# A change to a kernel

A Trainium2 kernel in Tile for eight cores. Each change is traced through the code before it is run; then its result is given, and at the end why.

## The inputs

From the reference program:

~~~python
D_MODEL = 2048
BATCH = 1
SEQ = 256
DEPTH = 1
GRID_W = 64
NA_HEAD_DIM = 64
NA_WIDTH = D_MODEL // 2
NA_HEADS = NA_WIDTH // NA_HEAD_DIM
NA_WIN_ROWS = 8
NA_WIN_COLS = 16
HG_KEY_DIM = 128
HG_VAL_DIM = 128
HG_WIDTH = D_MODEL // 2
HG_HEADS = HG_WIDTH // HG_VAL_DIM
HG_KEY_WIDTH = HG_HEADS * HG_KEY_DIM
HG_CHUNK = 64
N_BRANCHES = 2
NORM_EPS = 1e-6
IN_COLS = 4 * NA_WIDTH + 3 * HG_KEY_WIDTH + 2 * HG_WIDTH + N_BRANCHES * D_MODEL
kernel_name = "hybrid_natten_hgrn2_gated_merge_encoder"
_drawn_inputs = setup_float32
def setup_float32(seed: int = 0) -> dict:
    key = jax.random.key(0)
    ks = jax.random.split(key, 11)
    f32 = jnp.float32
    nrm = lambda k, s: jax.random.normal(k, s, f32)
    x = nrm(ks[0], (BATCH, SEQ, D_MODEL))
    norm_pre_w = 1.0 + 0.02 * nrm(ks[1], (DEPTH, D_MODEL))
    w_in = nrm(ks[2], (DEPTH, D_MODEL, IN_COLS)) * D_MODEL ** -0.5
    b_gate = 0.02 * nrm(ks[3], (DEPTH, N_BRANCHES * D_MODEL))
    na_rel_bias = 0.1 * nrm(ks[4], (DEPTH, NA_HEADS, 2 * NA_WIN_ROWS - 1, 2 * NA_WIN_COLS - 1))
    hg_lb_logits = 0.5 * nrm(ks[5], (DEPTH + 1, 2, HG_KEY_WIDTH))
    hg_norm_w = 1.0 + 0.02 * nrm(ks[6], (DEPTH, HG_WIDTH))
    w_branch = nrm(ks[7], (DEPTH, NA_WIDTH + HG_WIDTH, D_MODEL)) * NA_WIDTH ** -0.5
    w_out = nrm(ks[8], (DEPTH, D_MODEL, D_MODEL)) * D_MODEL ** -0.5
    norm_post_w = 1.0 + 0.02 * nrm(ks[9], (DEPTH, D_MODEL))
    return {"x": x, "norm_pre_w": norm_pre_w, "w_in": w_in, "b_gate": b_gate,
            "na_rel_bias": na_rel_bias, "hg_lb_logits": hg_lb_logits, "hg_norm_w": hg_norm_w,
            "w_branch": w_branch, "w_out": w_out, "norm_post_w": norm_post_w}
def setup_float32(seed=0):
    import zlib
    import numpy as np
    out = dict(_drawn_inputs(seed))
    spreads = {}
    factors = {'b_gate': 8.0, 'na_rel_bias': 12.269, 'hg_norm_w': 11.446, 'norm_post_w': 11.275}
    for name, (base, spread) in spreads.items():
        noise = np.random.default_rng([zlib.crc32(name.encode()), seed]).standard_normal(out[name].shape)
        drawn = base * np.exp(spread * noise) if base else spread * noise
        out[name] = __import__('jax').numpy.asarray(drawn.astype(out[name].dtype))
    for name, factor in factors.items():
        out[name] = (out[name] * factor).astype(out[name].dtype)
    return out
def setup_inputs():
    return {k: jnp.asarray(v).astype(jnp.bfloat16) for k, v in setup_float32(0).items()}
~~~

## The kernel

This version passes the check below. Lines that stand in the diff are not repeated here, as marked.

~~~python
import concourse.bass as bass
import concourse.tile as tile
from concourse import mybir
BF = mybir.dt.bfloat16
F32 = mybir.dt.float32
I8 = mybir.dt.int8
ACT = mybir.ActivationFunctionType
ALU = mybir.AluOpType
AX = mybir.AxisListType
GROUP = [list(range(8))]
ALL8 = ("core_a", "core_b", "hbm")
T = 256
# ... lines 13 to 18 stand in the diff
        "hg_lb_logits": (None, None, ALL8),
        "hg_norm_w": (None, ALL8),
        "w_branch": (None, None, ALL8),
        "w_out": (None, None, ALL8),
        "norm_post_w": (None, ALL8),
    }
def kernel(tc, ins, outs):
    nc = tc.nc
    V, S, G, PE, SP = nc.vector, nc.scalar, nc.gpsimd, nc.tensor, nc.sync
    x, w_in = ins["x"], ins["w_in"]
    out = outs[0]
    with tc.tile_pool(name="sb", bufs=1) as sb, tc.tile_pool(
        name="wk", bufs=2
    ) as wk, tc.tile_pool(name="ps", bufs=8, space=bass.MemoryType.PSUM) as ps:
        def bank(dt=F32):
# ... lines 34 to 83 stand in the diff
        S.dma_start(out=hnw[:], in_=ins["hg_norm_w"][0, :].rearrange("(p o) -> p o", o=1))
        bg = sb.tile([128, 4], BF, name="bg")
        apid = S.partition_id()
        for b in range(2):
            S.dma_start(
                out=bg[:, 2 * b : 2 * b + 2],
# ... lines 90 to 97 stand in the diff
            for h in range(2):
                G.dma_start(
                    out=nb[(r % 2) * 64 : (r % 2) * 64 + 64, r // 2, h, :, :],
                    in_=bass.AP(tensor=rpb, offset=h * 465 + (7 - r) * 31 - 48, ap=[[1, 64], [31, 4], [1, 64]]),
                )
# ... lines 103 to 126 stand in the diff
            G.memset(m_[:], 1)
            for b in range(4):
                blk = m_[32 * b : 32 * b + 32, :, :, :]
                G.affine_select(out=blk, in_=blk, pattern=[[0, 2], [16 * sgn, 2], [sgn, 16]], compare_op=ALU.is_ge, fill=0.0, base=0, channel_multiplier=-sgn)
                if sgn == 1:
# ... lines 132 to 143 stand in the diff
        S.activation(out=dl[:], in_=dl[:], func=ACT.Exp)
# ... lines 145 to 167 stand in the diff
                    V.tensor_scalar(out=xT[:, k, :], in0=pt[:, kk * T : (kk + 1) * T], scalar1=npwf[:, k : k + 1], scalar2=None, op0=ALU.mult)
                else:
# ... lines 170 to 413 stand in the diff
~~~

## The check

Each version is built for the chip and then run in the instruction-level simulator with its race detector on. The run must end, and the outputs must be finite and agree with the reference within bounds. A version can fail by a data race, a semaphore race, a deadlock, NaN or inf, wrong values, a read of memory that it has not written, or a refusal by the build. The simulator fills memory that was never written with NaN and refuses most reads of bytes that still belong to an earlier tile. Tile gives a tile its slot at its first write; tiles of one tag take their slots in the order in which the code first writes them, while other ready work may be reordered; a deadlock over slots is found when the kernel is built. The race detector takes semaphore waits and drains, with what follows from them, as order. Queue order serves between TensorE's matmuls and transposes, except in the row-tile case below; on another engine it does not order a compute instruction's write after an earlier compute instruction's read, whatever the distance. It also counts as data races, when nothing orders them, two engines on one PSUM bank and 32-partition quadrant, reads included; two matmuls from different row tiles of one tiling mode into one bank and quadrant; and two Pool instructions in which different Q7 cores both read or both write the same 16 partitions, the cores being counted from each operand's start partition. A wait on an engine's compute instruction covers its earlier compute instructions. Most reads of SBUF or PSUM bytes last written under another tensor's name are refused, padding included.

## Change 1, to the kernel above

~~~diff
--- before.py
+++ after.py
@@ -13,6 +13,7 @@
 D = 2048
 KC = 16
 EPS = 1e-6
+CLAMP = -40.0
 def input_shard_spec():
     return {
         "na_rel_bias": (None, ALL8, None, None),
@@ -34,50 +35,52 @@
             return ps.tile([128, 512 if dt == F32 else 1024], dt, name="bank", tag="bank")
         epst = sb.tile([128, 1], F32, name="epst")
         G.memset(epst[:], EPS)
+        one1 = sb.tile([128, 1], F32, name="one1")
+        G.memset(one1[:], 1.0)
         def rsqrt(dst, src, scale):
             S.activation(out=dst, in_=src, func=ACT.Ln, scale=scale, bias=epst[:, 0:1])
             S.activation(out=dst, in_=dst, func=ACT.Exp, scale=-0.5)
+        def sigmoid_clamped(dst, zc):
+            S.activation(out=dst, in_=zc, func=ACT.Exp, scale=-1.0)
+            S.activation(out=dst, in_=dst, func=ACT.Ln, bias=one1[:, 0:1])
+            S.activation(out=dst, in_=dst, func=ACT.Exp, scale=-1.0)
         S.preload_act_table_set("natural_log_exp_and_others")
         pid = SP.partition_id()
-        xs = sb.tile([128, 2, D], BF, name="xs")
+        xs = [sb.tile([128, D], BF, name=f"xs{tt}") for tt in range(2)]
         for tt in range(2):
-            SP.dma_start(out=xs[:, tt, :], in_=x[0, tt * 128 : (tt + 1) * 128, :])
+            SP.dma_start(out=xs[tt][:], in_=x[0, tt * 128 : (tt + 1) * 128, :])
         npw = sb.tile([128, KC], BF, name="npw")
         S.dma_start(out=npw[:], in_=ins["norm_pre_w"][0, :].rearrange("(k p) -> p k", p=128))
         def load_cols(name, base, n, parts=2):
-            t = sb.tile([128, KC, n], BF, name=name)
+            t = [sb.tile([128, KC // parts, n], BF, name=f"{name}{h}") for h in range(parts)]
             step = KC // parts
             for h in range(parts):
                 SP.dma_start(
-                    out=t[:, h * step : (h + 1) * step, :],
+                    out=t[h][:],
                     in_=w_in[0, h * step * 128 : (h + 1) * step * 128, bass.ds(pid * n + base, n)].rearrange(
                         "(k p) c -> p k c", p=128
                     ),
                 )
-            return t
+            return lambda k: t[k // step][:, k % step, :]
+        def load_full(name, src, parts=2):
+            t = [sb.tile([128, KC // parts, 256], BF, name=f"{name}{h}") for h in range(parts)]
+            step = KC // parts
+            for h in range(parts):
+                SP.dma_start(out=t[h][:], in_=src[0, h * step * 128 : (h + 1) * step * 128, :].rearrange("(k p) c -> p k c", p=128))
+            return lambda k: t[k // step][:, k % step, :]
         w_ff = load_cols("w_ff", 5120, 128)
         w_fb = load_cols("w_fb", 6144, 128)
         w_hq = load_cols("w_hq", 4096, 128)
         w_hi = load_cols("w_hi", 7168, 128)
-        w_hz = load_cols("w_hz", 8192, 128)
         w_k = load_cols("w_k", 1024, 128)
         w_q = load_cols("w_q", 0, 128)
         w_v = load_cols("w_v", 2048, 128)
+        w_hz = load_cols("w_hz", 8192, 128)
         w_z = load_cols("w_z", 3072, 128)
         w_ga = load_cols("w_ga", 9216, 256)
+        wb = load_full("wb", ins["w_branch"])
         w_gb = load_cols("w_gb", 9216 + 2048, 256)
-        wb = sb.tile([128, KC, 256], BF, name="wb")
-        wo = sb.tile([128, KC, 256], BF, name="wo")
-        for h in range(2):
-            SP.dma_start(
-                out=wb[:, h * 8 : h * 8 + 8, :],
-                in_=ins["w_branch"][0, h * 1024 : (h + 1) * 1024, :].rearrange("(k p) c -> p k c", p=128),
-            )
-        for h in range(2):
-            SP.dma_start(
-                out=wo[:, h * 8 : h * 8 + 8, :],
-                in_=ins["w_out"][0, h * 1024 : (h + 1) * 1024, :].rearrange("(k p) c -> p k c", p=128),
-            )
+        wo = load_full("wo", ins["w_out"])
         lbl = sb.tile([128, 2, 2], BF, name="lbl")
         S.dma_start(out=lbl[:], in_=ins["hg_lb_logits"][:, :, :].rearrange("l d p -> p l d"))
         hnw = sb.tile([128, 1], BF, name="hnw")
@@ -90,8 +93,7 @@
                 in_=ins["b_gate"][0, bass.ds(apid * 256 + 2048 * b, 256)].rearrange("(c p) -> p c", p=128),
             )
         wpost = sb.tile([128, 256], BF, name="wpost")
-        S.dma_start(out=wpost[:], in_=ins["norm_post_w"][0:1, :].partition_broadcast(128) if False else bass.AP(
-            tensor=ins["norm_post_w"], offset=0, ap=[[0, 128], [1, 256]]))
+        S.dma_start(out=wpost[:], in_=bass.AP(tensor=ins["norm_post_w"], offset=0, ap=[[0, 128], [1, 256]]))
         nb = sb.tile([128, 2, 2, 4, 64], BF, name="nb")
         rpb = ins["na_rel_bias"]
         for r in range(4):
@@ -103,24 +105,14 @@
         ident = sb.tile([128, 128], BF, name="ident")
         G.memset(ident[:], 1.0)
         G.affine_select(out=ident[:], in_=ident[:], pattern=[[-1, 128]], compare_op=ALU.is_equal, fill=0.0, base=0, channel_multiplier=1)
-        flip = sb.tile([128, 128], BF, name="flip")
-        G.memset(flip[:], 0.0)
-        for p0 in (0, 64):
-            G.memset(flip[p0 : p0 + 64, p0 : p0 + 64], 1.0)
-            G.affine_select(out=flip[p0 : p0 + 64, p0 : p0 + 64], in_=flip[p0 : p0 + 64, p0 : p0 + 64], pattern=[[1, 64]], compare_op=ALU.is_equal, fill=0.0, base=-63, channel_multiplier=1)
         ones = sb.tile([128, 128], BF, name="ones")
         G.memset(ones[:], 1.0)
-        onesf = sb.tile([128, 2, T], F32, name="onesf")
-        G.memset(onesf[:], 1.0)
-        for half in range(2):
-            p0 = half * 64
-            for qt in range(2):
-                G.affine_select(
-                    out=nb[p0 : p0 + 64, qt, :, :, 0:48], in_=nb[p0 : p0 + 64, qt, :, :, 0:48],
-                    pattern=[[0, 2], [0, 4], [1, 48]], compare_op=ALU.is_ge, fill=-1e30, base=-55, channel_multiplier=1)
-                G.affine_select(
-                    out=nb[p0 : p0 + 64, qt, :, :, 16:64], in_=nb[p0 : p0 + 64, qt, :, :, 16:64],
-                    pattern=[[0, 2], [0, 4], [-1, 48]], compare_op=ALU.is_ge, fill=-1e30, base=54, channel_multiplier=-1)
+        z16 = sb.tile([128, 2, 2, T], BF, name="z16")
+        G.memset(z16[:], 0.0)
+        lf1 = sb.tile([128, 2, 32], F32, name="lf1")
+        lf2 = sb.tile([128, 2, 32], F32, name="lf2")
+        G.memset(lf1[:], 0.0)
+        G.memset(lf2[:], 0.0)
         mf = sb.tile([128, 2, 2, 16], I8, name="mf")
         mb = sb.tile([128, 2, 2, 16], I8, name="mb")
         for m_, sgn in ((mf, 1), (mb, -1)):
@@ -132,12 +124,26 @@
                     G.affine_select(out=blk, in_=blk, pattern=[[0, 2], [-16, 2], [0, 16]], compare_op=ALU.is_ge, fill=0.0, base=0, channel_multiplier=1)
                 else:
                     G.affine_select(out=blk, in_=blk, pattern=[[0, 2], [16, 2], [0, 16]], compare_op=ALU.is_ge, fill=0.0, base=15, channel_multiplier=-1)
+        flip = sb.tile([128, 128], BF, name="flip")
+        G.memset(flip[:], 0.0)
+        for p0 in (0, 64):
+            G.memset(flip[p0 : p0 + 64, p0 : p0 + 64], 1.0)
+            G.affine_select(out=flip[p0 : p0 + 64, p0 : p0 + 64], in_=flip[p0 : p0 + 64, p0 : p0 + 64], pattern=[[1, 64]], compare_op=ALU.is_equal, fill=0.0, base=-63, channel_multiplier=1)
+        for half in range(2):
+            p0 = half * 64
+            for qt in range(2):
+                G.affine_select(
+                    out=nb[p0 : p0 + 64, qt, :, :, 0:48], in_=nb[p0 : p0 + 64, qt, :, :, 0:48],
+                    pattern=[[0, 2], [0, 4], [1, 48]], compare_op=ALU.is_ge, fill=-1e30, base=-55, channel_multiplier=1)
+                G.affine_select(
+                    out=nb[p0 : p0 + 64, qt, :, :, 16:64], in_=nb[p0 : p0 + 64, qt, :, :, 16:64],
+                    pattern=[[0, 2], [0, 4], [-1, 48]], compare_op=ALU.is_ge, fill=-1e30, base=54, channel_multiplier=-1)
         npwf = sb.tile([128, KC], F32, name="npwf")
         V.tensor_copy(npwf[:], npw[:])
         hnwf = sb.tile([128, 1], F32, name="hnwf")
         V.tensor_copy(hnwf[:], hnw[:])
-        nbg = sb.tile([128, 4], F32, name="nbg")
-        V.tensor_scalar(out=nbg[:], in0=bg[:], scalar1=-1.0, scalar2=None, op0=ALU.mult)
+        bgf = sb.tile([128, 4], F32, name="bgf")
+        V.tensor_copy(bgf[:], bg[:])
         dl = sb.tile([128, 2, 2], F32, name="dl")
         V.tensor_tensor(out=dl[:, 0, :], in0=lbl[:, 1, :], in1=lbl[:, 0, :], op=ALU.subtract)
         V.tensor_tensor(out=dl[:, 1, :], in0=lbl[:, 0, :], in1=lbl[:, 1, :], op=ALU.subtract)
@@ -145,23 +151,26 @@
         lb2 = sb.tile([128, 2, 2], F32, name="lb2")
         V.tensor_scalar(out=lb2[:], in0=dl[:], scalar1=1.0, scalar2=None, op0=ALU.add)
         V.reciprocal(out=lb2[:], in_=lb2[:])
-        nolb = sb.tile([128, 2], F32, name="nolb")
-        V.tensor_scalar(out=nolb[:], in0=lb2[:, 1, :], scalar1=-1.0, scalar2=None, op0=ALU.mult)
+        lnol = sb.tile([128, 2], F32, name="lnol")
+        S.activation(out=lnol[:], in_=lb2[:, 1, :], func=ACT.Ln)
         xT = sb.tile([128, KC, T], BF, name="xT")
-        xn = sb.tile([128, 2, D], BF, name="xn")
-        ss = sb.tile([128, 2], F32, name="ss")
+        ss = sb.tile([128, 2, 2], F32, name="ss")
         rs = sb.tile([128, 2], F32, name="rs")
+        xn = [sb.tile([128, D], BF, name=f"xn{tt}") for tt in range(2)]
         for tt in range(2):
-            junk = wk.tile([128, D], BF, name="junk")
-            S.activation(out=junk[:], in_=xs[:, tt, :], func=ACT.Square, accum_out=ss[:, tt : tt + 1])
-            rsqrt(rs[:, tt : tt + 1], ss[:, tt : tt + 1], 1.0 / D)
-            V.tensor_scalar(out=xn[:, tt, :], in0=xs[:, tt, :], scalar1=rs[:, tt : tt + 1], scalar2=None, op0=ALU.mult)
+            junk = wk.tile([128, D // 2], BF, name="junk")
+            S.activation(out=junk[:], in_=xs[tt][:, 0:1024], func=ACT.Square, accum_out=ss[:, tt, 0:1])
+            junkv = wk.tile([128, D // 2], BF, name="junkv")
+            V.scalar_tensor_tensor(out=junkv[:], in0=xs[tt][:, 1024:2048], scalar=1.0, in1=xs[tt][:, 1024:2048], op0=ALU.mult, op1=ALU.mult, accum_out=ss[:, tt, 1:2])
+            V.tensor_tensor(out=rs[:, tt : tt + 1], in0=ss[:, tt, 0:1], in1=ss[:, tt, 1:2], op=ALU.add)
+            rsqrt(rs[:, tt : tt + 1], rs[:, tt : tt + 1], 1.0 / D)
+            V.tensor_scalar(out=xn[tt][:], in0=xs[tt][:], scalar1=rs[:, tt : tt + 1], scalar2=None, op0=ALU.mult)
         for k4 in range(4):
             pt = bank(BF)
             for kk in range(4):
                 k = k4 * 4 + kk
                 for tt in range(2):
-                    PE.transpose(pt[:, kk * T + tt * 128 : kk * T + tt * 128 + 128], xn[:, tt, k * 128 : (k + 1) * 128], ident[:])
+                    PE.transpose(pt[:, kk * T + tt * 128 : kk * T + tt * 128 + 128], xn[tt][:, k * 128 : (k + 1) * 128], ident[:])
             for kk in range(4):
                 k = k4 * 4 + kk
                 if kk % 2 == 0:
@@ -170,244 +179,238 @@
                     S.activation(out=xT[:, k, :], in_=pt[:, kk * T : (kk + 1) * T], func=ACT.Copy, scale=npwf[:, k : k + 1])
         def projT(dst, w, c0=0):
             for k in range(KC):
-                PE.matmul(dst, lhsT=w[:, k, c0 : c0 + 128], rhs=xT[:, k, :], start=(k == 0), stop=(k == KC - 1))
+                PE.matmul(dst, lhsT=w(k)[:, c0 : c0 + 128], rhs=xT[:, k, :], start=(k == 0), stop=(k == KC - 1))
         def proj(dst, w):
             for tt in range(2):
                 for k in range(KC):
-                    PE.matmul(dst[:, tt * 128 : tt * 128 + 128], lhsT=xT[:, k, tt * 128 : tt * 128 + 128], rhs=w[:, k, :], start=(k == 0), stop=(k == KC - 1))
-        def silu_from(dst, zps, scale_ap=None):
-            e = wk.tile([128, T], F32, name="silu_e")
-            S.activation(out=e[:], in_=zps, func=ACT.Exp, scale=-1.0)
-            V.tensor_scalar(out=e[:], in0=e[:], scalar1=1.0, scalar2=None, op0=ALU.add)
-            V.reciprocal(out=e[:], in_=e[:])
-            V.tensor_tensor(out=dst, in0=zps, in1=e[:], op=ALU.mult)
-            if scale_ap is not None:
-                G.tensor_scalar(out=dst, in0=dst, scalar1=scale_ap, scalar2=None, op0=ALU.mult)
-        pf = bank()
-        projT(pf[:, 0:T], w_ff)
-        projT(pf[:, T : 2 * T], w_fb)
-        u = sb.tile([128, 2, T], F32, name="u")
-        S.activation(out=u[:], in_=pf[:], func=ACT.Exp, scale=-1.0)
-        V.tensor_scalar(out=u[:], in0=u[:], scalar1=1.0, scalar2=None, op0=ALU.add)
-        V.reciprocal(out=u[:], in_=u[:])
-        lf = sb.tile([128, 2, T], F32, name="lf")
-        qk = sb.tile([128, 3, T], F32, name="qk")
-        for d in range(2):
-            S.activation(out=lf[:, d, :], in_=u[:, d, :], func=ACT.Ln, scale=lb2[:, 1, d : d + 1], bias=lb2[:, 0, d : d + 1])
-            G.tensor_scalar(out=qk[:, 2 * d, :], in0=u[:, d, :], scalar1=nolb[:, d : d + 1], scalar2=lb2[:, 1, d : d + 1], op0=ALU.mult, op1=ALU.add)
-        Z = sb.tile([128, 520], F32, name="Z")
-        V.memset(Z[:, 0:1], 0.0)
-        V.tensor_tensor_scan(out=Z[:, 1:513], data0=onesf[:].rearrange("p a b -> p (a b)"), data1=lf[:].rearrange("p a b -> p (a b)"), initial=0.0, op0=ALU.mult, op1=ALU.add)
-        pq = bank()
-        projT(pq[:, 0:T], w_hq)
-        V.tensor_copy(qk[:, 1, :], pq[:, 0:T])
-        zt = Z[:]
-        def zap(off, dims):
-            return bass.AP(tensor=zt.tensor, offset=zt.offset + off, ap=[list(zt.ap[0])] + dims)
-        lvl = {}
-        for B in (128, 64, 32, 16):
-            nblk = T // (2 * B)
-            dv = wk.tile([128, 2, T], F32, name="dv")
-            for d in range(2):
+                    PE.matmul(dst[:, tt * 128 : tt * 128 + 128], lhsT=xT[:, k, tt * 128 : tt * 128 + 128], rhs=w(k), start=(k == 0), stop=(k == KC - 1))
+        oE = [sb.tile([128, 8, 2, 128], BF, name=f"oE{tt}") for tt in range(2)]
+        yE = [sb.tile([128, 8, 2, 128], BF, name=f"yE{tt}") for tt in range(2)]
+        zE = [sb.tile([128, 8, 260], BF, name=f"zE{tt}") for tt in range(2)]
+        with tc.collective(replica_groups=GROUP, shared_outs=[t[:] for t in oE + yE + zE], sems=6) as cc:
+            def gather(i, dst, src, pat):
+                inc = cc.remote_dma_broadcast_einops(dst, src, remote_sem=cc.sems[i], repeat=pat)
+                cc.wait_inc(cc.sems[i], inc, acquire=[dst])
+            qk = sb.tile([128, 3, T], F32, name="qk")
+            ZW = 264
+            Z = sb.tile([128, 2, ZW], F32, name="Z")
+            V.memset(Z[:, :, 0:1], 0.0)
+            for d, w in enumerate((w_ff, w_fb)):
+                pf = bank()
+                projT(pf[:, 0:T], w)
+                fl = wk.tile([128, T], F32, name="fl")
+                V.tensor_scalar(out=fl[:], in0=pf[:, 0:T], scalar1=CLAMP, scalar2=None, op0=ALU.max)
+                e = wk.tile([128, T], F32, name="e")
+                S.activation(out=e[:], in_=fl[:], func=ACT.Exp, scale=-1.0)
+                l1 = wk.tile([128, T], F32, name="l1")
+                S.activation(out=l1[:], in_=e[:], func=ACT.Ln, bias=one1[:, 0:1])
+                l2 = wk.tile([128, T], F32, name="l2")
+                S.activation(out=l2[:], in_=e[:], func=ACT.Ln, scale=lb2[:, 0, d : d + 1], bias=one1[:, 0:1])
+                V.tensor_tensor_scan(out=Z[:, d, 1 : 1 + T], data0=l2[:], data1=l1[:], initial=0.0, op0=ALU.add, op1=ALU.subtract)
+                G.tensor_tensor(out=fl[:], in0=fl[:], in1=l1[:], op=ALU.add)
+                S.activation(out=qk[:, 2 * d, :], in_=fl[:], func=ACT.Exp, scale=-1.0, bias=lnol[:, d : d + 1])
+            pq = bank()
+            projT(pq[:, 0:T], w_hq)
+            V.tensor_copy(qk[:, 1, :], pq[:, 0:T])
+            zt = Z[:]
+            def zap(off, dims):
+                return bass.AP(tensor=zt.tensor, offset=zt.offset + off, ap=[list(zt.ap[0])] + dims)
+            def rel(dst, blk, ref):
+                n = T // blk
                 V.tensor_tensor(
-                    out=dv[:, d, :].rearrange("p (n b) -> p n b", b=2 * B),
-                    in0=zap(1 + 255 * d, [[2 * B, nblk], [1, 2 * B]]),
-                    in1=zap(256 * d + B, [[2 * B, nblk], [0, 2 * B]]),
+                    out=dst.rearrange("p d (n b) -> p d n b", b=blk),
+                    in0=zap(1, [[ZW - 1, 2], [blk, n], [1, blk]]),
+                    in1=zap(ref, [[ZW, 2], [blk, n], [0, blk]]),
                     op=ALU.subtract)
-            dvv = dv[:].rearrange("p d (n h b) -> p (d n) h b", h=2, b=B)
-            S.activation(out=dvv[:, :, 0, :], in_=dvv[:, :, 0, :], func=ACT.Exp, scale=-1.0)
-            S.activation(out=dvv[:, :, 1, :], in_=dvv[:, :, 1, :], func=ACT.Exp, scale=1.0)
-            L = sb.tile([128, 2, T], BF, name=f"L{B}")
-            dv5 = dv[:].rearrange("p d (n h b) -> p d n h b", h=2, b=B)
-            L5 = L[:].rearrange("p d (n h b) -> p d n h b", h=2, b=B)
-            q5 = qk[:].rearrange("p d (n h b) -> p d n h b", h=2, b=B)
-            for d in range(2):
-                V.tensor_tensor(out=L5[:, d, :, 0, :], in0=dv5[:, d, :, 0, :], in1=q5[:, d, :, 0, :], op=ALU.mult)
-                G.tensor_tensor(out=L5[:, d, :, 1, :], in0=dv5[:, d, :, 1, :], in1=q5[:, d + 1, :, 1, :], op=ALU.mult)
-            lvl[B] = L
-        dm = sb.tile([128, 2, T], F32, name="dm")
-        for d in range(2):
-            V.tensor_tensor(
-                out=dm[:, d, :].rearrange("p (n b) -> p n b", b=16),
-                in0=zap(1 + 255 * d, [[16, 16], [1, 16]]),
-                in1=zap(256 * d + 8, [[16, 16], [0, 16]]),
-                op=ALU.subtract)
-        V.tensor_scalar(out=dm[:], in0=dm[:], scalar1=-80.0, scalar2=80.0, op0=ALU.max, op1=ALU.min)
-        ep = sb.tile([128, 2, T], F32, name="ep")
-        en = sb.tile([128, 2, T], F32, name="en")
-        S.activation(out=ep[:], in_=dm[:], func=ACT.Exp)
-        S.activation(out=en[:], in_=dm[:], func=ACT.Exp, scale=-1.0)
-        lq = sb.tile([128, 2, T], BF, name="lq")
-        lk = sb.tile([128, 2, T], BF, name="lk")
-        V.tensor_tensor(out=lq[:, 0, :], in0=ep[:, 0, :], in1=qk[:, 1, :], op=ALU.mult)
-        G.tensor_tensor(out=lk[:, 0, :], in0=en[:, 0, :], in1=qk[:, 0, :], op=ALU.mult)
-        V.tensor_tensor(out=lq[:, 1, :], in0=en[:, 1, :], in1=qk[:, 1, :], op=ALU.mult)
-        G.tensor_tensor(out=lk[:, 1, :], in0=ep[:, 1, :], in1=qk[:, 2, :], op=ALU.mult)
-        pp = bank()
-        ppv = pp[:].rearrange("p (a t) -> p a t", t=T)
-        for B in (128, 64, 32):
-            L = lvl[B]
-            for n in range(T // (2 * B)):
-                lo, mid, hi = n * 2 * B, n * 2 * B + B, (n + 1) * 2 * B
-                for d in range(2):
-                    s0, s1 = (lo, mid) if d == 0 else (mid, hi)
-                    t0, t1 = (mid, hi) if d == 0 else (lo, mid)
-                    PE.matmul(ppv[s0 % 128 : s0 % 128 + B, s0 // 128, t0:t1], lhsT=L[:, d, s0:s1], rhs=L[:, d, t0:t1], start=True, stop=True)
-        pl = bank()
-        plv = pl[:, 0:256].rearrange("p (v a t) -> p v a t", v=4, a=2)
-        L16 = lvl[16]
-        z16 = sb.tile([128, 2, 2, T], BF, name="z16")
-        G.memset(z16[:], 0.0)
-        l16v = L16[:].rearrange("p d (n h b) -> p d n h b", h=2, b=16)
-        zv = z16[:].rearrange("p d w (n h b) -> p d w n h b", h=2, b=16)
-        for d in range(2):
-            G.tensor_copy(zv[:, d, 0, :, d, :], l16v[:, d, :, d, :])
-            G.tensor_copy(zv[:, d, 1, :, 1 - d, :], l16v[:, d, :, 1 - d, :])
-        for a in range(2):
-            for b in range(4):
-                c0 = a * 128 + b * 32
-                o = slice(b * 32, b * 32 + 32)
-                for d in range(2):
-                    PE.matmul(plv[o, d, a, :], lhsT=z16[:, d, 0, c0 : c0 + 32], rhs=z16[:, d, 1, c0 : c0 + 32], start=True, stop=True)
-                    PE.matmul(plv[o, 2 + d, a, :], lhsT=lk[:, d, c0 : c0 + 32], rhs=lq[:, d, c0 : c0 + 32], start=True, stop=True)
-        pT = sb.tile([128, 2, T], BF, name="pT")
-        for a in range(2):
+            lvl = {}
+            for B in (128, 64, 32, 16):
+                dv = wk.tile([128, 2, T], F32, name="dv")
+                rel(dv[:], 2 * B, B)
+                dvv = dv[:].rearrange("p d (n h b) -> p (d n) h b", h=2, b=B)
+                S.activation(out=dvv[:, :, 0, :], in_=dvv[:, :, 0, :], func=ACT.Exp, scale=-1.0)
+                S.activation(out=dvv[:, :, 1, :], in_=dvv[:, :, 1, :], func=ACT.Exp, scale=1.0)
+                dv5 = dv[:].rearrange("p d (n h b) -> p d n h b", h=2, b=B)
+                q5 = qk[:].rearrange("p d (n h b) -> p d n h b", h=2, b=B)
+                if B > 16:
+                    L = sb.tile([128, 2, T], BF, name=f"L{B}")
+                    L5 = L[:].rearrange("p d (n h b) -> p d n h b", h=2, b=B)
+                    V.tensor_tensor(out=L5[:, :, :, 0, :], in0=dv5[:, :, :, 0, :], in1=q5[:, 0:2, :, 0, :], op=ALU.mult)
+                    G.tensor_tensor(out=L5[:, :, :, 1, :], in0=dv5[:, :, :, 1, :], in1=q5[:, 1:3, :, 1, :], op=ALU.mult)
+                    lvl[B] = L
+                else:
+                    zv = z16[:].rearrange("p d w (n h b) -> p d w n h b", h=2, b=16)
+                    for d in range(2):
+                        V.tensor_tensor(out=zv[:, d, d, :, 0, :], in0=dv5[:, d, :, 0, :], in1=q5[:, d, :, 0, :], op=ALU.mult)
+                        G.tensor_tensor(out=zv[:, d, 1 - d, :, 1, :], in0=dv5[:, d, :, 1, :], in1=q5[:, d + 1, :, 1, :], op=ALU.mult)
+            dm = sb.tile([128, 2, T], F32, name="dm")
+            rel(dm[:], 16, 8)
+            V.tensor_scalar(out=dm[:], in0=dm[:], scalar1=-80.0, scalar2=80.0, op0=ALU.max, op1=ALU.min)
+            ep = sb.tile([128, 2, T], F32, name="ep")
+            en = sb.tile([128, 2, T], F32, name="en")
+            S.activation(out=ep[:], in_=dm[:], func=ACT.Exp)
+            S.activation(out=en[:], in_=dm[:], func=ACT.Exp, scale=-1.0)
+            lq = sb.tile([128, 2, T], BF, name="lq")
+            lk = sb.tile([128, 2, T], BF, name="lk")
+            V.tensor_tensor(out=lq[:, 0, :], in0=ep[:, 0, :], in1=qk[:, 1, :], op=ALU.mult)
+            G.tensor_tensor(out=lk[:, 0, :], in0=en[:, 0, :], in1=qk[:, 0, :], op=ALU.mult)
+            V.tensor_tensor(out=lq[:, 1, :], in0=en[:, 1, :], in1=qk[:, 1, :], op=ALU.mult)
+            G.tensor_tensor(out=lk[:, 1, :], in0=ep[:, 1, :], in1=qk[:, 2, :], op=ALU.mult)
+            pv = bank()
+            proj(pv, w_hi)
+            hv = sb.tile([128, 2, 128], BF, name="hv")
+            V.tensor_copy(hv[:].rearrange("p a c -> p (a c)"), pv[:, 0:256])
+            pp = bank()
+            ppv = pp[:].rearrange("p (a t) -> p a t", t=T)
+            for B in (128, 64, 32):
+                L = lvl[B]
+                for n in range(T // (2 * B)):
+                    lo, mid, hi = n * 2 * B, n * 2 * B + B, (n + 1) * 2 * B
+                    for d in range(2):
+                        s0, s1 = (lo, mid) if d == 0 else (mid, hi)
+                        t0, t1 = (mid, hi) if d == 0 else (lo, mid)
+                        PE.matmul(ppv[s0 % 128 : s0 % 128 + B, s0 // 128, t0:t1], lhsT=L[:, d, s0:s1], rhs=L[:, d, t0:t1], start=True, stop=True)
+            pl = bank()
+            plv = pl[:, 0:128].rearrange("p (v a t) -> p v a t", v=2, a=2)
+            for a in range(2):
+                for b in range(4):
+                    c0 = a * 128 + b * 32
+                    o = slice(b * 32, b * 32 + 32)
+                    for d in range(2):
+                        PE.matmul(ppv[o, a, c0 : c0 + 32], lhsT=z16[:, d, 0, c0 : c0 + 32], rhs=z16[:, d, 1, c0 : c0 + 32], start=(d == 0), stop=(d == 1))
+                    for d in range(2):
+                        PE.matmul(plv[o, d, a, :], lhsT=lk[:, d, c0 : c0 + 32], rhs=lq[:, d, c0 : c0 + 32], start=True, stop=True)
+            pT = sb.tile([128, 2, T], BF, name="pT")
+            S.copy(pT[:, 0, :], ppv[:, 0, :])
+            V.copy_predicated(lf1[:].rearrange("p a t -> p (a t)"), mf[:].rearrange("p a h t -> p (a h t)"), plv[:, 0, :, :].rearrange("p a t -> p (a t)"))
+            V.copy_predicated(lf2[:].rearrange("p a t -> p (a t)"), mb[:].rearrange("p a h t -> p (a h t)"), plv[:, 1, :, :].rearrange("p a t -> p (a t)"))
+            S.copy(pT[:, 1, :], ppv[:, 1, :])
+            V.tensor_tensor(out=lf1[:], in0=lf1[:], in1=lf2[:], op=ALU.add)
+            def diag(ap, b, width):
+                return bass.AP(tensor=ap.tensor, offset=ap.offset + b * 32, ap=[list(ap.ap[0]), [T + 128, 2], [1, 32]])
             for b in range(4):
                 o = slice(b * 32, b * 32 + 32)
-                c0 = a * 128 + b * 32
-                if c0 > 0:
-                    S.copy(pT[o, a, 0:c0], ppv[o, a, 0:c0])
-                if c0 + 32 < T:
-                    V.tensor_copy(pT[o, a, c0 + 32 : T], ppv[o, a, c0 + 32 : T])
-        lf1 = sb.tile([128, 2, 32], F32, name="lf1")
-        lf2 = sb.tile([128, 2, 32], F32, name="lf2")
-        V.tensor_copy(lf1[:], plv[:, 0, :, :])
-        V.tensor_copy(lf2[:], plv[:, 1, :, :])
-        V.copy_predicated(lf1[:].rearrange("p a t -> p (a t)"), mf[:].rearrange("p a h t -> p (a h t)"), plv[:, 2, :, :].rearrange("p a t -> p (a t)"))
-        V.copy_predicated(lf2[:].rearrange("p a t -> p (a t)"), mb[:].rearrange("p a h t -> p (a h t)"), plv[:, 3, :, :].rearrange("p a t -> p (a t)"))
-        for b in range(4):
-            o = slice(b * 32, b * 32 + 32)
-            pto = pT[o, :, :]
-            dst = bass.AP(tensor=pto.tensor, offset=pto.offset + b * 32, ap=[list(pto.ap[0]), [T + 128, 2], [1, 32]])
-            V.tensor_tensor(out=dst, in0=lf1[o, :, :], in1=lf2[o, :, :], op=ALU.add)
-        pv = bank()
-        proj(pv, w_hi)
-        hv = sb.tile([128, 2, 128], BF, name="hv")
-        V.tensor_copy(hv[:].rearrange("p a c -> p (a c)"), pv[:, 0:256])
-        pz = bank()
-        projT(pz[:, 0:T], w_hz)
-        zs_b = sb.tile([128, T], F32, name="zs_b")
-        silu_from(zs_b[:], pz[:, 0:T], scale_ap=hnwf[:, 0:1])
-        oT = sb.tile([128, 2, T], BF, name="oT")
-        po = bank()
-        for st in range(2):
-            PE.matmul(po[:, 0:T], lhsT=hv[:, st, :], rhs=pT[:, st, :], start=(st == 0), stop=(st == 1))
-        osq = sb.tile([128, T], BF, name="osq")
-        S.activation(out=osq[:], in_=po[:, 0:T], func=ACT.Square)
-        pn = bank()
-        PE.matmul(pn[:, 0:T], lhsT=ones[:], rhs=osq[:], start=True, stop=True)
-        rb = sb.tile([128, T], F32, name="rb")
-        rsqrt(rb[:], pn[:, 0:T], 1.0 / 128)
-        G.tensor_tensor(out=rb[:], in0=rb[:], in1=zs_b[:], op=ALU.mult)
-        V.tensor_tensor(out=oT[:, 1, :], in0=po[:, 0:T], in1=rb[:], op=ALU.mult)
-        pk = bank()
-        projT(pk[:, 0:T], w_k)
-        projT(pk[:, T : 2 * T], w_q)
-        kT = sb.tile([128, T], BF, name="kT")
-        qT = sb.tile([128, T], BF, name="qT")
-        V.tensor_copy(kT[:], pk[:, 0:T])
-        S.activation(out=qT[:], in_=pk[:, T : 2 * T], func=ACT.Copy, scale=0.125)
-        pw = bank()
-        proj(pw, w_v)
-        av = sb.tile([128, 2, 128], BF, name="av")
-        V.tensor_copy(av[:].rearrange("p a c -> p (a c)"), pw[:, 0:256])
-        pza = bank()
-        projT(pza[:, 0:T], w_z)
-        zs_a = sb.tile([128, T], F32, name="zs_a")
-        silu_from(zs_a[:], pza[:, 0:T])
-        PT = sb.tile([128, 2, 2, T], BF, name="PT")
-        poa = bank()
-        for h in range(2):
-            sp = bank()
-            spv = sp[:].rearrange("p (a t) -> p a t", t=T)
-            hs = slice(h * 64, h * 64 + 64)
+                V.tensor_tensor(out=diag(pT[o, :, :], b, T), in0=diag(ppv[o, :, :], b, T), in1=lf1[o, :, :], op=ALU.add)
+            po = bank()
+            for st in range(2):
+                PE.matmul(po[:, 0:T], lhsT=hv[:, st, :], rhs=pT[:, st, :], start=(st == 0), stop=(st == 1))
+            ob = sb.tile([128, T], F32, name="ob")
+            V.tensor_copy(ob[:], po[:, 0:T])
+            osq = sb.tile([128, T], BF, name="osq")
+            S.activation(out=osq[:], in_=po[:, 0:T], func=ACT.Square)
+            pn = bank()
+            PE.matmul(pn[:, 0:T], lhsT=ones[:], rhs=osq[:], start=True, stop=True)
+            rb = sb.tile([128, T], F32, name="rb")
+            rsqrt(rb[:], pn[:, 0:T], 1.0 / 128)
+            G.tensor_tensor(out=ob[:], in0=ob[:], in1=rb[:], op=ALU.mult)
+            pk = bank()
+            projT(pk[:, 0:T], w_k)
+            kT = sb.tile([128, T], BF, name="kT")
+            V.tensor_copy(kT[:], pk[:, 0:T])
+            pqa = bank()
+            projT(pqa[:, 0:T], w_q)
+            qT = sb.tile([128, T], BF, name="qT")
+            S.activation(out=qT[:], in_=pqa[:, 0:T], func=ACT.Copy, scale=0.125)
+            sps = []
             for qt in range(2):
-                PE.matmul(spv[:, qt, :], lhsT=qT[hs, qt * 128 : qt * 128 + 128], rhs=kT[hs, :], start=True, stop=False)
-                PE.matmul(spv[:, qt, :], lhsT=flip[:], rhs=nb[:, qt, h, :, :].rearrange("p j c -> p (j c)"), start=False, stop=True)
-            mx = wk.tile([128, 2], F32, name="mx")
-            V.tensor_reduce(out=mx[:], in_=spv[:, :, :], axis=AX.X, op=ALU.max, negate=True)
-            pe = wk.tile([128, 2, T], F32, name="pe")
-            sm = wk.tile([128, 2], F32, name="sm")
+                sp = bank()
+                spv = sp[:].rearrange("p (h t) -> p h t", t=T)
+                sps.append(spv)
+                for h in range(2):
+                    hs = slice(h * 64, h * 64 + 64)
+                    PE.matmul(spv[:, h, :], lhsT=qT[hs, qt * 128 : qt * 128 + 128], rhs=kT[hs, :], start=True, stop=False)
+                    PE.matmul(spv[:, h, :], lhsT=flip[:], rhs=nb[:, qt, h, :, :].rearrange("p j c -> p (j c)"), start=False, stop=True)
+            pw = bank()
+            proj(pw, w_v)
+            av = sb.tile([128, 2, 128], BF, name="av")
+            S.copy(av[:].rearrange("p a c -> p (a c)"), pw[:, 0:256])
+            poas = []
             for qt in range(2):
-                S.activation(out=pe[:, qt, :], in_=spv[:, qt, :], func=ACT.Exp, bias=mx[:, qt : qt + 1], accum_out=sm[:, qt : qt + 1])
-            V.reciprocal(out=sm[:], in_=sm[:])
-            pb = wk.tile([128, 2, T], BF, name="pb")
-            for qt in range(2):
-                V.tensor_scalar(out=pb[:, qt, :], in0=pe[:, qt, :], scalar1=sm[:, qt : qt + 1], scalar2=None, op0=ALU.mult)
-            ptb = bank(BF)
-            ptv = ptb[:, 0:512].rearrange("p (a t) -> p a t", t=T)
-            for qt in range(2):
-                for kt in range(2):
-                    PE.transpose(ptv[:, kt, qt * 128 : qt * 128 + 128], pb[:, qt, kt * 128 : kt * 128 + 128], ident[:])
-            V.tensor_copy(PT[:, h, :, :], ptv)
-            for kt in range(2):
-                PE.matmul(poa[:, h * T : (h + 1) * T], lhsT=av[:, kt, :], rhs=PT[:, h, kt, :], start=(kt == 0), stop=(kt == 1))
-            V.tensor_tensor(out=oT[hs, 0, :], in0=poa[hs, h * T : (h + 1) * T], in1=zs_a[hs, :], op=ALU.mult)
-        gt = sb.tile([128, 2, 2, T], F32, name="gt")
-        for b, wg in enumerate((w_ga, w_gb)):
-            pg = bank()
-            for c in range(2):
-                projT(pg[:, c * T : (c + 1) * T], wg, c * 128)
-                S.activation(out=gt[:, b, c, :], in_=pg[:, c * T : (c + 1) * T], func=ACT.Exp, scale=-1.0, bias=nbg[:, 2 * b + c : 2 * b + c + 1])
-            G.tensor_scalar(out=gt[:, b, :, :], in0=gt[:, b, :, :], scalar1=1.0, scalar2=None, op0=ALU.add)
-            V.reciprocal(out=gt[:, b, :, :], in_=gt[:, b, :, :])
-        oE = sb.tile([128, 8, 2, T], BF, name="oE")
-        with tc.collective(replica_groups=GROUP, shared_outs=[oE[:]], sems=1) as cc:
-            (r0,) = cc.sems
-            inc = cc.remote_dma_broadcast_einops(oE[:], oT[:], remote_sem=r0, repeat="R p a f -> S p R a f")
-            cc.wait_inc(r0, inc, acquire=[oE[:]])
-        yT = sb.tile([128, 2, T], BF, name="yT")
-        pya, pyb = bank(), bank()
-        for b, py in enumerate((pya, pyb)):
-            for c in range(2):
-                for r in range(8):
-                    PE.matmul(py[:, c * T : (c + 1) * T], lhsT=wb[:, b * 8 + r, c * 128 : c * 128 + 128], rhs=oE[:, r, b, :], start=(r == 0), stop=(r == 7))
-        ya = sb.tile([128, 2, T], F32, name="ya")
-        yb = sb.tile([128, 2, T], F32, name="yb")
-        V.tensor_tensor(out=ya[:].rearrange("p c t -> p (c t)"), in0=pya[:], in1=gt[:, 0, :, :].rearrange("p c t -> p (c t)"), op=ALU.mult)
-        V.tensor_tensor(out=yb[:].rearrange("p c t -> p (c t)"), in0=pyb[:], in1=gt[:, 1, :, :].rearrange("p c t -> p (c t)"), op=ALU.mult)
-        V.tensor_tensor(out=yT[:], in0=ya[:], in1=yb[:], op=ALU.add)
-        yE = sb.tile([128, 8, 2, T], BF, name="yE")
-        with tc.collective(replica_groups=GROUP, shared_outs=[yE[:]], sems=1) as cc:
-            (r0,) = cc.sems
-            inc = cc.remote_dma_broadcast_einops(yE[:], yT[:], remote_sem=r0, repeat="R p a f -> S p R a f")
-            cc.wait_inc(r0, inc, acquire=[yE[:]])
-        pzz = bank()
-        zm = sb.tile([128, 2, 260], BF, name="zm")
-        sz = sb.tile([128, 2], F32, name="sz")
-        for tt in range(2):
-            for kk in range(KC):
-                PE.matmul(pzz[:, tt * T : (tt + 1) * T], lhsT=yE[:, kk // 2, kk % 2, tt * 128 : tt * 128 + 128], rhs=wo[:, kk, :], start=(kk == 0), stop=(kk == KC - 1))
-            junk2 = wk.tile([128, 256], BF, name="junk2")
-            S.activation(out=junk2[:], in_=pzz[:, tt * T : (tt + 1) * T], func=ACT.Square, accum_out=sz[:, tt : tt + 1])
-            V.tensor_tensor(out=zm[:, tt, 0:256], in0=pzz[:, tt * T : (tt + 1) * T], in1=wpost[:], op=ALU.mult)
-        V.tensor_copy(zm[:, :, 256], sz[:])
-        V.tensor_tensor(out=zm[:, :, 257], in0=sz[:], in1=zm[:, :, 256], op=ALU.subtract)
-        V.memset(zm[:, :, 258:260], 0.0)
-        zE = sb.tile([128, 8, 2, 260], BF, name="zE")
-        with tc.collective(replica_groups=GROUP, shared_outs=[zE[:]], sems=1) as cc:
-            (r0,) = cc.sems
-            inc = cc.remote_dma_broadcast_einops(zE[:], zm[:], remote_sem=r0, repeat="R p a f -> S p R a f")
-            cc.wait_inc(r0, inc, acquire=[zE[:]])
-        sst = sb.tile([128, 2], F32, name="sst")
-        fo = sb.tile([128, 2, D], BF, name="fo")
-        for tt in range(2):
-            V.tensor_reduce(out=sst[:, tt : tt + 1], in_=zE[:, :, tt, 256:258], axis=AX.XY, op=ALU.add)
-            rsqrt(sst[:, tt : tt + 1], sst[:, tt : tt + 1], 1.0 / D)
-            for hh in range(2):
-                V.scalar_tensor_tensor(
-                    out=fo[:, tt, hh * 1024 : (hh + 1) * 1024].rearrange("p (r c) -> p r c", c=256),
-                    in0=zE[:, 4 * hh : 4 * hh + 4, tt, 0:256], scalar=sst[:, tt : tt + 1],
-                    in1=xs[:, tt, hh * 1024 : (hh + 1) * 1024].rearrange("p (r c) -> p r c", c=256),
-                    op0=ALU.mult, op1=ALU.add)
-                (SP if hh == 0 else S).dma_start(out=out[0, tt * 128 : (tt + 1) * 128, hh * 1024 : (hh + 1) * 1024], in_=fo[:, tt, hh * 1024 : (hh + 1) * 1024])
+                spv = sps[qt]
+                mx = wk.tile([128, 2], F32, name="mx")
+                V.tensor_reduce(out=mx[:], in_=spv, axis=AX.X, op=ALU.max, negate=True)
+                pe = wk.tile([128, 2, T], BF, name="pe")
+                sm = wk.tile([128, 2], F32, name="sm")
+                for h in range(2):
+                    S.activation(out=pe[:, h, :], in_=spv[:, h, :], func=ACT.Exp, bias=mx[:, h : h + 1], accum_out=sm[:, h : h + 1])
+                V.reciprocal(out=sm[:], in_=sm[:])
+                for h in range(2):
+                    V.tensor_scalar(out=pe[:, h, :], in0=pe[:, h, :], scalar1=sm[:, h : h + 1], scalar2=None, op0=ALU.mult)
+                ptb = bank(BF)
+                ptv = ptb[:, 0:512].rearrange("p (h a t) -> p h a t", h=2, t=128)
+                for h in range(2):
+                    for kt in range(2):
+                        PE.transpose(ptv[:, h, kt, :], pe[:, h, kt * 128 : kt * 128 + 128], ident[:])
+                PT = wk.tile([128, 2, 2, 128], BF, name="PT")
+                V.tensor_copy(PT[:], ptv)
+                poa = bank()
+                poas.append(poa)
+                for h in range(2):
+                    for kt in range(2):
+                        PE.matmul(poa[:, h * 128 : (h + 1) * 128], lhsT=av[:, kt, :], rhs=PT[:, h, kt, :], start=(kt == 0), stop=(kt == 1))
+            zc = []
+            for i, w in enumerate((w_hz, w_z)):
+                pz = bank()
+                projT(pz[:, 0:T], w)
+                c = sb.tile([128, T], F32, name=f"zc{i}")
+                V.tensor_scalar(out=c[:], in0=pz[:, 0:T], scalar1=CLAMP, scalar2=None, op0=ALU.max)
+                sg = wk.tile([128, T], F32, name="sg")
+                sigmoid_clamped(sg[:], c[:])
+                if i == 0:
+                    V.scalar_tensor_tensor(out=c[:], in0=c[:], scalar=hnwf[:, 0:1], in1=sg[:], op0=ALU.mult, op1=ALU.mult)
+                else:
+                    V.tensor_tensor(out=c[:], in0=c[:], in1=sg[:], op=ALU.mult)
+                zc.append(c)
+            oT = [sb.tile([128, 2, 128], BF, name=f"oT{tt}") for tt in range(2)]
+            for tt in range(2):
+                ts = slice(tt * 128, tt * 128 + 128)
+                V.tensor_tensor(out=oT[tt][:, 1, :], in0=ob[:, ts], in1=zc[0][:, ts], op=ALU.mult)
+                for h in range(2):
+                    hs = slice(h * 64, h * 64 + 64)
+                    V.tensor_tensor(out=oT[tt][hs, 0, :], in0=poas[tt][hs, h * 128 : (h + 1) * 128], in1=zc[1][hs, ts], op=ALU.mult)
+                gather(tt, oE[tt][:], oT[tt][:], "R p a f -> S p R a f")
+            gt = sb.tile([128, 2, 2, T], F32, name="gt")
+            for b, wg in enumerate((w_ga, w_gb)):
+                pg = bank()
+                for c in range(2):
+                    projT(pg[:, c * T : (c + 1) * T], wg, c * 128)
+                    V.tensor_scalar(out=gt[:, b, c, :], in0=pg[:, c * T : (c + 1) * T], scalar1=bgf[:, 2 * b + c : 2 * b + c + 1], scalar2=CLAMP, op0=ALU.add, op1=ALU.max)
+                sigmoid_clamped(gt[:, b, :, :], gt[:, b, :, :])
+            yT = [sb.tile([128, 2, 128], BF, name=f"yT{tt}") for tt in range(2)]
+            for tt in range(2):
+                ts = slice(tt * 128, tt * 128 + 128)
+                py = bank()
+                pyv = py[:].rearrange("p (b c t) -> p b c t", b=2, c=2)
+                for b in range(2):
+                    for c in range(2):
+                        for r in range(8):
+                            PE.matmul(pyv[:, b, c, :], lhsT=wb(b * 8 + r)[:, c * 128 : c * 128 + 128], rhs=oE[tt][:, r, b, :], start=(r == 0), stop=(r == 7))
+                yg = wk.tile([128, 2, 2, 128], F32, name="yg")
+                V.tensor_tensor(out=yg[:], in0=pyv, in1=gt[:, :, :, ts], op=ALU.mult)
+                V.tensor_tensor(out=yT[tt][:], in0=yg[:, 0, :, :], in1=yg[:, 1, :, :], op=ALU.add)
+                gather(2 + tt, yE[tt][:], yT[tt][:], "R p a f -> S p R a f")
+            zm = [sb.tile([128, 260], BF, name=f"zm{tt}") for tt in range(2)]
+            for tt in range(2):
+                V.memset(zm[tt][:, 258:260], 0.0)
+            for tt in range(2):
+                pzz = bank()
+                for kk in range(KC):
+                    PE.matmul(pzz[:, 0:256], lhsT=yE[tt][:, kk // 2, kk % 2, :], rhs=wo(kk), start=(kk == 0), stop=(kk == KC - 1))
+                junk2 = wk.tile([128, 256], BF, name="junk2")
+                sz = wk.tile([128, 1], F32, name="sz")
+                S.activation(out=junk2[:], in_=pzz[:, 0:256], func=ACT.Square, accum_out=sz[:])
+                V.tensor_tensor(out=zm[tt][:, 0:256], in0=pzz[:, 0:256], in1=wpost[:], op=ALU.mult)
+                V.tensor_copy(zm[tt][:, 256:257], sz[:])
+                V.tensor_tensor(out=zm[tt][:, 257:258], in0=sz[:], in1=zm[tt][:, 256:257], op=ALU.subtract)
+                gather(4 + tt, zE[tt][:], zm[tt][:], "R p f -> S p R f")
+            for tt in range(2):
+                sst = wk.tile([128, 1], F32, name="sst")
+                V.tensor_reduce(out=sst[:], in_=zE[tt][:, :, 256:258], axis=AX.XY, op=ALU.add)
+                rsqrt(sst[:], sst[:], 1.0 / D)
+                fo = [wk.tile([128, 1024], BF, name=f"fo{hh}") for hh in range(2)]
+                for hh in range(2):
+                    V.scalar_tensor_tensor(
+                        out=fo[hh][:].rearrange("p (r c) -> p r c", c=256),
+                        in0=zE[tt][:, 4 * hh : 4 * hh + 4, 0:256], scalar=sst[:, 0:1],
+                        in1=xs[tt][:, hh * 1024 : (hh + 1) * 1024].rearrange("p (r c) -> p r c", c=256),
+                        op0=ALU.mult, op1=ALU.add)
+                    (SP if hh == 0 else S).dma_start(out=out[0, tt * 128 : (tt + 1) * 128, hh * 1024 : (hh + 1) * 1024], in_=fo[hh][:])
~~~

### Trace

**Step 1. The hunks.**
- `CLAMP`, `one1`, `sigmoid_clamped` are new.
- `xs`, `xn` and all weights become lists of tiles, weights read through `w(k)`. `w_hz` and `wb` move in the load order.
- The `wpost` DMA loses a dead branch. `flip` and the `nb` masks move later; `onesf` goes; zeroed `z16`, `lf1`, `lf2` come early.
- `nbg` becomes `bgf`, `nolb` becomes `lnol`.
- The norm splits its square sum over ScalarE and VectorE, into `ss[128,2,2]`.
- `oE`, `yE`, `zE` become pairs under one collective with six semaphores and six gathers.
- The gate becomes `l1`, `l2` and one scan per direction into `Z[128,2,264]`.
- The 16-level cross products go into `ppv`; `pl` shrinks to 128 columns.
- Attention banks are per `qt`, both heads in one bank. The tail works per token half.

**Step 2. Weights.** `t[h]` is `[128, 8, n]`, filled from rows `h*1024` to `(h+1)*1024`. `return lambda k: t[k // step][:, k % step, :]` gives k=0 → tile 0, slot 0; k=7 → tile 0, slot 7; k=8 → tile 1, slot 0; k=15 → tile 1, slot 7. Each call has its own `t` and `step`. Names such as `w_ff0`, `xs1`, `oE0` are distinct. The old code kept `L128` to `L16` live in a one-buffer pool under differing names, so the name separates slots.

**Step 3. Norm.** `ss[:, tt, 0:1]` comes from ScalarE over columns 0:1024 and `ss[:, tt, 1:2]` from `scalar_tensor_tensor` over 1024:2048, with both inputs from partition 0 and an fp32 accumulator. Their sum is in `rs` before `rsqrt`. The Trainium skill does not list which forms take an accumulator for this instruction; nothing printed rules it out.

**Step 4. Gate algebra and Z.** With e = exp(-fl), f = lb0 + lb1/(1+e) = (1 + lb0·e)/(1+e), so ln f = `l2 - l1`. The scan's add then subtract forms that running sum. The key is lb1·e/(1+e), which is exp(-(fl+l1)+`lnol`). The clamp bounds e by exp(40), about 2.4e17, finite in fp32. `fl` is altered in place only after `e` reads it, an ordinary tracked dependency.

`Z[:, :, 0:1]` is zeroed, columns 1..256 are scanned, and 257..263 stay unwritten. In `rel`, in0 is `zap(1, [[ZW - 1, 2], ...])`: d=0 covers columns 1..256; d=1 starts at flat 264, row 1 column 0, and ends at column 255. The reference for 2B=256 is column 128 of each row; for blk=16 the last is 8+240=248. No read reaches 257.

**Step 5. z16.** Half 0 goes to `zv[:, d, d, :, 0, :]`: d=0 is the stationary half 0, d=1 the moving half 0. Half 1 goes to `zv[:, d, 1 - d, :, 1, :]`: d=0 moving, d=1 stationary. The removed copies had the same placement. Remaining halves hold the memset's zeros.

**Step 6. Accumulation in ppv.** `start=(d == 0), stop=(d == 1)` runs two consecutive matmuls per 32-block. The first clears bits in its bank and quadrant, the second adds; the `plv` matmuls between blocks use another bank. The off-diagonal groups are each one matmul and already complete, and a clear leaves data alone. Blocks a=0,b=0 (columns 0:32) and a=1,b=3 (columns 224:256) are the diagonals that levels 128, 64 and 32 never write.

Does masking lose the cross part? The mask covers only pairs inside a 16-block, where the cross product is zero, so zero-filled `lf1` plus `ppv` equals the old overlay. `diag` steps 384: b=3 reads 96 and 480, ending at 511 of a 512-word bank. Its inputs are one PSUM and one SBUF operand.

**Step 7. PSUM readers.** ScalarE copies `ppv`, then VectorE adds from the same bank. Both are accesses of one tile, and Tile serializes two engines on a bank. `pT`'s diagonal is written after the copy, which is a tracked overlap.

**Step 8. Attention scores.** Formerly a bank held one head; now, for each `qt`, its order is:
1. `qT[0:64]` matmul, rows 0–63, start, columns 0:256.
2. `flip` matmul, all 128 rows, columns 0:256.
3. `qT[64:128]` matmul, rows 64–127, start, columns 256:512.
4. `flip` again.

Matmuls 1 and 3 are different row tiles of the 64-row mode on one bank and all quadrants. Are they adjacent or free to run together? The Trainium skill warns that two such writes can collide on a bank. Matmul 2 stands between them, occupies all rows and is not of that tiling mode. Queue order holds between 1 and 2, and between 2 and 3, because a full-row matmul is not a separate row tile beside either. Order 1→2→3 follows if the detector chains queue order; if it tests only the pair 1, 3, it reports a race. This stays the main exposure. Matmul 3's start clears bits only after group 0 has finished in queue order, so the values hold.

**Step 9. Softmax and output.** `mx` and `sm` are per head. `pe` is bf16, and its transposes write bf16 `ptb`. `PT[:, h, kt, :]` multiplies `av[:, kt, :]` into 128-column groups, each finished before the next start. `oT` takes rows `hs` from matching partitions.

**Step 10. Bank slots.** At the peak `poa0`, `poa1`, `pz`, and the recent `ptb` and `sp` banks are held. `poa0` waits for `zc[1]`, which needs two `pz` banks in code order. That stays below eight. `wk` tags have at most two simultaneous users.

**Step 11. Gathers.** Each `cc.sems[i]` serves one gather, and its wait acquires that destination. Every shared buffer is filled once and not reused. `zm` has columns 0:258 computed and 258:260 set before its gather. The builder's treatment of compute inside the collective is not printed.

**Step 12. Tail and space.** `py` holds four complete groups of 128 columns. `gt` is biased and clamped, then turned into a sigmoid in place. `sst` reads the gathered sum and its remainder. Main tiles (weights about 70 KB, activations and gathers about 50 KB, work about 40 KB) stay well below 208 KiB.

**Step 13. Weighing.** Values and initialisation follow through. The riskiest new access is head 1's score matmul into head 0's bank, separated by the full-row `lhsT=flip[:]` matmul in the queue. The forecast is a pass, with a data race there as the main alternative.

Verdict before the run: it passes the check (chance of passing: 60 in 100).

### Result

The version failed with a data race.

~~~text
concourse.bass_interp.WorkerRaceCondition: Worker process crashed during simulation: 1 (exit code 1), 2 (exit code 1), 3 (exit code 1), 4 (exit code 1), 5 (exit code 1), 6 (exit code 1), 7 (exit code 1), 8 (exit code 1)
Worker 1 raised bass_rust.PsumBankConflict: PSUM bank conflict (core 0): PE WRITE(bank_609) and the earlier PE WRITE(bank_609) both use PSUM bank 2, partitions 0-31, and nothing orders them: the earlier instruction is PE instruction #388 and engine PE is only synchronized with PE instructions through #386. PSUM collision: two Tensor Engine matmuls from different row tiles (stationary operands at SBUF partitions 0 and 64, tiling mode 64x128) write the same PSUM bank quadrant (partitions 0-127 and 0-127) without ordering. The PE array runs different row tiles of one tiling mode concurrently; on  [cut]
Prior Instruction I-610 :  PE Matmult wait:S[DVE_88]>=52 out=[dt.float32@bank_609_set:[[512, 128], [1, 256]]] in=[dt.bfloat16@kT_588_set:[[256, 64], [1, 256]], dt.bfloat16@qT_607_set:[[256, 64], [1, 128]]] start_tensor_calc=True stop_tensor_calc=False tile_size=(64, 128) tile_position=(0, 0) ldweights=False  layer=timed_kernel
Current Instruction I-612 :  PE Matmult out=[dt.float32@bank_609_set+256:[[512, 128], [1, 256]]] in=[dt.bfloat16@kT_588_set+16384:[[256, 64], [1, 256]], dt.bfloat16@qT_607_set+16384:[[256, 64], [1, 128]]] start_tensor_calc=True stop_tensor_calc=False tile_size=(64, 128) tile_position=(64, 0) ldweights=False  update:S[PE_88]+=3 layer=timed_kernel
Prior Instruction Traceback:
File "kernel.py", line 320, in kernel
PE.matmul(spv[:, h, :], lhsT=qT[hs, qt * 128 : qt * 128 + 128], rhs=kT[hs, :], start=True, stop=False)
~~~

## Trying a fix

Step 8 names this pair: I-610 is its matmul 1, tile_position (0, 0), and I-612 its matmul 3, (64, 0), both in bank 2. The message's #388 against #386 shows that the detector takes no order from the `flip` matmul between them. Each head needs its own bank.

~~~diff
--- before.py
+++ after.py
@@ -312,12 +312,12 @@
             S.activation(out=qT[:], in_=pqa[:, 0:T], func=ACT.Copy, scale=0.125)
             sps = []
-            for qt in range(2):
+            for h in range(2):
                 sp = bank()
-                spv = sp[:].rearrange("p (h t) -> p h t", t=T)
+                spv = sp[:].rearrange("p (a t) -> p a t", t=T)
                 sps.append(spv)
-                for h in range(2):
-                    hs = slice(h * 64, h * 64 + 64)
-                    PE.matmul(spv[:, h, :], lhsT=qT[hs, qt * 128 : qt * 128 + 128], rhs=kT[hs, :], start=True, stop=False)
-                    PE.matmul(spv[:, h, :], lhsT=flip[:], rhs=nb[:, qt, h, :, :].rearrange("p j c -> p (j c)"), start=False, stop=True)
+                hs = slice(h * 64, h * 64 + 64)
+                for qt in range(2):
+                    PE.matmul(spv[:, qt, :], lhsT=qT[hs, qt * 128 : qt * 128 + 128], rhs=kT[hs, :], start=True, stop=False)
+                    PE.matmul(spv[:, qt, :], lhsT=flip[:], rhs=nb[:, qt, h, :, :].rearrange("p j c -> p (j c)"), start=False, stop=True)
             pw = bank()
             proj(pw, w_v)
@@ -326,11 +326,11 @@
             poas = []
             for qt in range(2):
-                spv = sps[qt]
                 mx = wk.tile([128, 2], F32, name="mx")
-                V.tensor_reduce(out=mx[:], in_=spv, axis=AX.X, op=ALU.max, negate=True)
+                for h in range(2):
+                    V.tensor_reduce(out=mx[:, h : h + 1], in_=sps[h][:, qt, :], axis=AX.X, op=ALU.max, negate=True)
                 pe = wk.tile([128, 2, T], BF, name="pe")
                 sm = wk.tile([128, 2], F32, name="sm")
                 for h in range(2):
-                    S.activation(out=pe[:, h, :], in_=spv[:, h, :], func=ACT.Exp, bias=mx[:, h : h + 1], accum_out=sm[:, h : h + 1])
+                    S.activation(out=pe[:, h, :], in_=sps[h][:, qt, :], func=ACT.Exp, bias=mx[:, h : h + 1], accum_out=sm[:, h : h + 1])
                 V.reciprocal(out=sm[:], in_=sm[:])
                 for h in range(2):
~~~

Each score bank now receives one 64-row tile position plus full-row `flip` matmuls, as in the passing kernel, so no conflicting pair remains there. Two score banks are still used. Both now live until the second `qt`'s exponentials, which come before `ptb` and `poa` of that turn, so eight slots suffice. Softmax reads the same head and token columns. What remains is a second fault in the gathers or the tail, which the run had not reached. Chance of passing: 77 in 100.

The patched version passed the check.

The run confirms that, with one bank per head, the race is gone and no later fault shows in the simulator; it was not run on a chip. The patch cures the fault: both score matmuls of a bank use the same 64 rows. It gives up the change's score bank per `qt`: both banks stay held until the second `qt`'s exponentials, and the single maximum reduction becomes two. No other printed matmul contracts 64 rows.

## Why change 1 failed

The deciding rule is in the check: queue order serves between TensorE's matmuls and transposes, "except in the row-tile case below", which is two matmuls from different row tiles of one tiling mode into one bank and quadrant. Both outputs span 128 partitions, so every quadrant is shared, and disjoint columns do not help. The old kernel took a bank per head, so each bank saw only one `hs`.

The PSUM page of the Trainium skill measures error 1004 or wrong sums for concurrent row tiles in one bank and quadrant.

The trace in hindsight. Step 8 found the exact pair and called it the main exposure, but left it resting on a condition: "Order 1→2→3 follows if the detector chains queue order". The stated check already withdraws queue order in the row-tile case, and nothing printed says that an intervening full-row matmul restores it. Having left the question open, step 13 nevertheless counted `lhsT=flip[:]` as the separation and forecast a pass. Holding the pair against that exception would have decided it. Comparing the loops shows only where the pair comes from: formerly `sp = bank()` stood under `for h`; now it stands under `for qt`, and `hs` changes inside the bank. The same pair recurs for qt=1. Step 8's point about `start` bits concerned values, not this collision.

Two smaller slips did not decide the run. Step 6 names two diagonal blocks that levels 128, 64 and 32 never write, but they write none of the eight. Step 12's 50 KB is used up by `xs`, `xn`, `xT` and the gathered buffers alone; the smaller tiles add over 30 KB, so the total still fits but is not well below 208 KiB. The patched version passed with the gate, the gathers and the tail as the change wrote them.

To carry over. When a change regroups matmuls so that different row tiles of one tiling mode, here operands at partitions 0 and 64, write one PSUM bank and 32-partition quadrant, give them separate banks or look for a real wait between them; a full-row matmul queued between them does not satisfy the check.
